# A change to a kernel

A Trainium2 kernel in Tile. Each change is traced through the code before it is run; then its result is given, and at the end why.

## The inputs

From the reference program:

~~~python
D_MODEL = 1024
BATCH = 1
SEQ = 512
DEPTH = 2
GRID_W = 64
CTX_LEN = 256
N_MIXERS = 3
Q_BLOCK = 128
ROPE_THETA = 10000.0
NORM_EPS = 1e-6
N_MOD = 6
MLA_HEADS = 8
MLA_Q_LORA = 512
MLA_KV_LORA = 256
MLA_NOPE = 128
MLA_ROPE = 64
MLA_V = 128
CONV_WIDTH = 3
CONV_DIM = D_MODEL
GQA_HEADS = 16
GQA_KV_HEADS = 8
GQA_HEAD_DIM = 128
MOE_GROUPS = 4
MOE_EXPERTS_PER_GROUP = 8
MOE_EXPERTS = MOE_GROUPS * MOE_EXPERTS_PER_GROUP
MOE_TOP_K = 2
MOE_FF = 512
MOE_BLOCK = 128
kernel_name = "hybrid_mla_conv_gqa_hier_moe_dit"
~~~

The reference program's inputs, by name, type and shape:

~~~text
x: float32 [1, 512, 1024]
c: float32 [1, 1024]
ctx: float32 [1, 256, 1024]
c_ctx: float32 [1024]
w_mod: float32 [2, 1024, 6144]
b_mod: float32 [2, 6144]
norm_mix_g: float32 [2, 1024]
norm_ffn_g: float32 [2, 1024]
mla_w_dq: float32 [1, 1024, 512]
mla_g_q: float32 [1, 512]
mla_w_uq: float32 [1, 512, 1536]
mla_w_dkv: float32 [1, 1024, 320]
mla_g_kv: float32 [1, 256]
mla_w_ukv: float32 [1, 256, 2048]
mla_w_o: float32 [1, 1024, 1024]
conv_w_in: float32 [1, 1024, 3072]
conv_w: float32 [1, 3, 1024]
conv_w_out: float32 [1, 1024, 1024]
gqa_w_qkv: float32 [0, 1024, 4096]
gqa_q_norm_g: float32 [0, 128]
gqa_k_norm_g: float32 [0, 128]
gqa_w_o: float32 [0, 2048, 1024]
moe_w_group: float32 [2, 1024, 4]
moe_b_group: float32 [2, 4]
moe_w_expert: float32 [2, 1024, 32]
moe_b_expert: float32 [2, 32]
moe_w_gate: float32 [2, 32, 1024, 512]
moe_w_up: float32 [2, 32, 1024, 512]
moe_w_down: float32 [2, 32, 512, 1024]
final_norm_g: float32 [1024]
~~~

## The kernel

This version passes the check below. Parts that the changes do not touch are left out, as marked.

~~~python
from contextlib import ExitStack
import numpy as np
import concourse.bass as bass
import concourse.tile as tile
from concourse import mybir
from concourse._compat import with_exitstack
F32 = mybir.dt.float32
F32R = mybir.dt.float32r
BF16 = mybir.dt.bfloat16
I32 = mybir.dt.int32
AF = mybir.ActivationFunctionType
ALU = mybir.AluOpType
AX = mybir.AxisListType.X
PSUM = bass.MemoryType.PSUM
P = 128
D = 1024
SEQ = 512
CTX = 256
NKEY = CTX + SEQ
DEPTH = 2
GRID_W = 64
HEADS = 8
ROPE = 64
NOPE = 128
QL = 512
KVL = 256
EXPERTS = 32
GROUPS = 4
PER = 8
FF = 512
SLOTS = 64
EPS = 1e-6
THETA = 10000.0
TILE = 2048
NTAB = 5
C_ID = 0
C_IOTA = C_ID + P
C_PIDX = C_IOTA + SEQ
C_TIDX = C_PIDX + 1
C_I8 = C_TIDX + 4
C_KEEP = C_I8 + PER
C_TRI = C_KEEP
C_COST = C_TRI + P
C_SINT = C_COST + 128
C_START = C_SINT + 128
C_COSQ = C_START
C_SINQ = C_COSQ + SEQ
C_PERM = C_SINQ + SEQ
C_ALL = C_PERM + P
# ... lines 50 to 74 left out
def backbone(ctx: ExitStack, tc: tile.TileContext, A, out):
    nc = tc.nc
    sync, act, dve, pool, pe = nc.sync, nc.scalar, nc.vector, nc.gpsimd, nc.tensor
    keep = ctx.enter_context(tc.tile_pool(name="keep", bufs=1))
    xq = ctx.enter_context(tc.tile_pool(name="xq", bufs=2))
    oz = ctx.enter_context(tc.tile_pool(name="oz", bufs=4))
    ws = ctx.enter_context(tc.tile_pool(name="ws", bufs=6))
    def wblk(name, dt=F32):
        return ws.tile([P, TILE], dt, tag="w", name=name)
    def ozblk(name, dt=F32R):
        return oz.tile([P, TILE], dt, tag="oz", name=name)
    def xblk(name, dt=F32):
        return xq.tile([P, TILE], dt, tag="x", name=name)
    def split(hi, lo, src, lo_engine=dve):
        act.copy(hi, src)
        lo_engine.tensor_sub(lo, src, hi.bitcast(F32))
    def mm3(o, ah, al, bh, bl, first, last):
        pe.matmul(o, ah, bh, start=first, stop=False)
        pe.matmul(o, ah, bl, start=False, stop=False)
        pe.matmul(o, al, bh, start=False, stop=last)
    st_kv = ExitStack()
    kv = st_kv.enter_context(tc.tile_pool(name="kv", bufs=1))
    st_c = ExitStack()
    cp_ = st_c.enter_context(tc.tile_pool(name="start", bufs=1))
    craw = cp_.tile([P, 2, 8], F32, name="craw")
    act.dma_start(craw[:, 0, :], A["c"][0].rearrange("(p j) -> p j", p=P))
    act.dma_start(craw[:, 1, :], A["c_ctx"].rearrange("(p j) -> p j", p=P))
    cond = cp_.tile([P, 8, 32], F32, name="cond")
# ... lines 103 to 105 left out
    lat = keep.tile([P, 8], F32, name="lat")
    dve.tensor_copy(lat, cond[:, :, 0])
    bcol, gcol = {}, {}
    def load_columns(l, pool_, eng):
        bcol[l] = pool_.tile([P, 6, 8], F32, name=f"bcol{l}{pool_.name}")
        gcol[l] = pool_.tile([P, 2, 8], F32, name=f"gcol{l}{pool_.name}")
        eng.dma_start(bcol[l], A["b_mod"][l].rearrange("(v p j) -> p v j", v=6, p=P))
        eng.dma_start(gcol[l][:, 0], A["norm_mix_g"][l].rearrange("(p j) -> p j", p=P))
        eng.dma_start(gcol[l][:, 1], A["norm_ffn_g"][l].rearrange("(p j) -> p j", p=P))
    def load_x(name, after_first=lambda: None):
        b = [xblk(f"{name}{i}") for i in range(2)]
        xs = [b[t // 2][:, t % 2 * D:(t % 2 + 1) * D] for t in range(4)]
        for t in range(4):
            sync.dma_start(xs[t], A["x"][0, t * P:(t + 1) * P])
            if t == 0:
                after_first()
        return xs
    kc = keep.tile([P, C_KEEP], F32, name="kc")
# ... lines 124 to 127 left out
    ones = keep.tile([P, P], F32, name="ones")
    dve.memset(ones, 1.0)
    nrm = keep.tile([P, 32], F32, name="nrm")
    cw = keep.tile([P, 3, 8], F32, name="cw")
    ones_b = keep.tile([P, P], BF16, name="ones_b")
    dve.memset(ones_b, 1.0)
    tri_b = keep.tile([P, P], BF16, name="tri_b")
    mcol = keep.tile([P, DEPTH, 6, 2, 8], F32, name="mcol")
    R = keep.tile([P, 4, EXPERTS, NTAB], BF16, name="R")
    posm = keep.tile([P, 4, EXPERTS], F32, name="posm")
    novi = keep.tile([1, EXPERTS], I32, name="novi")
    def mod_load(l, g, j, blk):
        wt = blk(f"wm{l}{g}{j}", F32)
        sync.dma_start(wt, A["w_mod"][l].rearrange("(p j) f -> p j f", j=8)[:, j, g * TILE:(g + 1) * TILE])
        return wt.rearrange("k (v p h q) -> k v h p q", v=2, p=P, h=2)
    def mod_product(mps, mv, j, first, last):
        for i in range(4):
            pe.matmul(mps[32 * i:32 * i + 32, :], cond[:, j, :], mv[:, i // 2, i % 2],
                      start=first, stop=last, tile_position=(0, 32 * i))
    def mod_finish(psum, macc, l, g):
        nr = 2 if (l, g) == (0, 0) else 1
        tps = psum.tile([P, 4, P], F32, tag="s1", name=f"mtp{l}{g}")
# ... lines 150 to 159 left out
    def mod_gain(l, v, nr):
        if v in (1, 4):
            for r in range(nr):
                c = mcol[:, l, v, r, :]
                dve.scalar_tensor_tensor(c, c, 1.0, gcol[l][:, 0 if v == 1 else 1, :], op0=ALU.add, op1=ALU.mult)
    def mod_steps(psum, wacc, l, v, h, blk, by_pool):
        mv = {}
        def load(n):
            mv[n] = blk(f"wm{l}{v}{h}{n}").rearrange("p (j f) -> p j f", j=4)
            sync.dma_start(mv[n], A["w_mod"][l].rearrange("(p j) f -> p j f", j=8)[
                :, 4 * n:4 * n + 4, v * D + h * 512:v * D + (h + 1) * 512])
        def step(j):
            w, c = mv[j // 4][:, j % 4], lat[:, j:j + 1]
            if j == 0:
                act.activation(wacc, w, AF.Identity, scale=c)
            elif by_pool:
                if j % 2:
                    dve.tensor_scalar_mul(w, w, c)
                else:
                    act.activation(w, w, AF.Identity, scale=c)
                pool.tensor_add(wacc, wacc, w)
            else:
                dve.scalar_tensor_tensor(wacc, w, c, wacc, op0=ALU.mult, op1=ALU.add)
        def finish():
            ps = psum.tile([P, 8], F32, tag="s1", name=f"mps{l}{v}{h}")
            wv = wacc.rearrange("k (p j) -> k p j", j=8)
            hs = slice(64 * h, 64 * h + 64)
            for j in range(8):
                pe.matmul(ps[hs, j:j + 1], wv[:, :, j], ones[:, :1], start=True, stop=True, tile_position=(0, 64 * h))
            dve.tensor_add(mcol[hs, l, v, 0, :], ps[hs], bcol[l][hs, v, :])
            if h:
                mod_gain(l, v, 1)
        return load, step, finish
    def diag_rows(diag, col):
        dve.tensor_mul(diag.rearrange("k (p j) -> k p j", j=8),
                       ident.unsqueeze(2).to_broadcast([P, P, 8]),
                       col.unsqueeze(1).to_broadcast([P, P, 8]))
    def rstd_of(sp, ss, n, dim, name, within=None):
        if within is None:
            v, s, r, t = (sp.tile([P, n], F32, tag=f"r{k}{n}", bufs=4 if k == "r" else 2, name=name + k) for k in "vsrt")
# ... lines 200 to 207 left out
        dve.tensor_mul(r, r, t)
        return r
    def sq_sum(dst, src, width, junk):
        act.activation(junk[:, :width], src, AF.Square, accum_out=dst)
    def norms(srcs, junk):
        r = []
        def start():
            act.activation(nrm[:, 31:], ones[:, :1], AF.Sqrt)
        def root(i):
            n, at = (3, 1)[i], 15 * i
            v = rstd_of(None, nrm[:, at:at + n], n, D, "", nrm[:, at + n:])
            r.extend(v[:, k:k + 1] for k in range(n))
        def step(i):
            at = 15 * (i // 3) + i % 3
            sq_sum(nrm[:, at:at + 1], srcs[i], D, junk(i))
            if i == 2:
                root(0)
        return r, start, step, lambda: root(1)
    def transposed(tp, src):
        v = src.rearrange("t (p j) -> t j p", j=8)
        for j in range(8):
            pe.transpose(tp[j // 4][:, j % 4, :], v[:, j, :], ident)
    gates = {(l, e, i): None for l in range(DEPTH) for e in range(EXPERTS) for i in range(4)}
    downs = {}
    def load_gates(l, n, blk):
        e, h, w = n // 4, n % 4 // 2, ("moe_w_gate", "moe_w_up")[n % 2]
        if e < EXPERTS:
            b = blk(f"gu{l}_{n}", F32).rearrange("p (j f) -> p j f", j=4)
            sync.dma_start(b, A[w][l, e].rearrange("(p j) f -> p j f", j=8)[:, 4 * h:4 * h + 4, :])
            gates[l, e, n % 4] = b
    def load_down(l, e):
        if e < EXPERTS:
            downs[l, e] = []
            for h in range(2):
                b = wblk(f"d{l}_{e}_{h}").rearrange("p (q f) -> p q f", q=2)
                sync.dma_start(b, A["moe_w_down"][l, e][256 * h:256 * h + 256].rearrange("(q p) f -> p q f", q=2))
                downs[l, e].append(b)
# ... lines 245 to 247 left out
        def load():
            for kh in range(2):
                raw = rawblk(f"wo{nm}{dh}{kh}")
                sync.dma_start(raw.rearrange("p (k f) -> p k f", k=4),
                               wv[:, 4 * kh:4 * kh + 4, dh * 512:(dh + 1) * 512])
                raws.append(raw)
        def make(kh, k):
            if k == 0:
                hi.append(blk(f"woh{nm}{dh}{kh}", F32R))
                lo.append(blk(f"wol{nm}{dh}{kh}", F32R))
            s = slice(k * 512, (k + 1) * 512)
            split(hi[kh][:, s], lo[kh][:, s], raws[kh][:, s], pool if k % 2 else dve)
# ... lines 260 to 263 left out
    def out_projection(psum, sp, l, hi, lo, halves, x, big, within, per_tile):
# ... lines 265 to 269 left out
        for dh in range(2):
            wh, wl = halves[dh]
            for t in range(4):
                ps = psum.tile([P, 512], F32, tag="s1", name=f"op{l}{dh}{t}")
                for k in range(8):
                    s = slice(k % 4 * 512, (k % 4 + 1) * 512)
                    mm3(ps, hi(k)[:, t * P:(t + 1) * P], lo(k)[:, t * P:(t + 1) * P],
                        wh[k // 4][:, s], wl[k // 4][:, s], k == 0, k == 7)
                    if k == 7:
                        within(dh, t)
                if n == 0:
                    for h in range(2):
                        gps = psum.tile([P, 512], F32, tag="s1", name=f"g1ps{l}{h}")
                        pe.matmul(gps, ones, diag[:, h * 512:(h + 1) * 512], start=True, stop=True)
                        act.copy(g1[:, h * 512:(h + 1) * 512], gps)
                tmp = opt[:, n % 4]
                n += 1
                dve.tensor_mul(tmp, ps, g1[:, dh * 512:(dh + 1) * 512])
                xs = x[t][:, dh * 512:(dh + 1) * 512]
                dve.tensor_add(xs, xs, tmp)
                per_tile(dh, t)
    def router_parts(psum, sp, l, x, big):
        NL = GROUPS + EXPERTS
        wr = sp.tile([P, 8, NL], F32, tag="wr", name=f"wr{l}")
        sync.dma_start(wr[:, :, :GROUPS], A["moe_w_group"][l].rearrange("(p j) f -> p j f", j=8))
        sync.dma_start(wr[:, :, GROUPS:], A["moe_w_expert"][l].rearrange("(p j) f -> p j f", j=8))
        bias = sp.tile([P, NL], F32, tag="bge", name=f"bge{l}")
        sync.dma_start(bias[:, :GROUPS], A["moe_b_group"][l].partition_broadcast(P))
        sync.dma_start(bias[:, GROUPS:], A["moe_b_expert"][l].partition_broadcast(P))
        lg = sp.tile([P, 4, NL], F32, tag="lg", name=f"lg{l}")
        shr = sp.tile([P, NL], F32, tag="shr", name=f"shr{l}")
        rs_ = sp.tile([P, 4, 8], F32, tag="rs", name=f"rs{l}")
        hold = {}
        tb = big(f"rtmp{l}")
        dve.memset(tb[:, :1], 0.0)
        fparts = [big(f"fp{l}{i}", BF16).rearrange("p (w f) -> p w f", w=4) for i in range(3)]
        def part(t, w):
            return (fparts[t][:, w] if t < 3 else fparts[w][:, 3]).rearrange("k (j p) -> k j p", j=8)
        def weights():
            ps = psum.tile([P, NL], F32, tag="s1", name=f"shp{l}")
            for j in range(8):
                pe.matmul(ps[:NL, 0:1], wr[:, j, :], mcol[:, l, 3, 0, j:j + 1], start=j == 0, stop=j == 7)
            dg = sp.tile([P, NL], F32, tag="shd", name=f"shd{l}")
            act.copy(dg[:NL, 0:1], ps[:NL, 0:1])
            dve.tensor_scalar_mul(dg[:NL], ident[:NL, :NL], dg[:NL, 0:1])
            for j in range(8):
                dve.tensor_scalar_mul(wr[:, j, :], wr[:, j, :], mcol[:, l, 4, 0, j:j + 1])
            hold["dg"] = dg
        def shifts():
            dg = hold["dg"]
            ps = psum.tile([P, NL], F32, tag="s1", name=f"shb{l}")
            pe.matmul(ps, ones[:NL, :], dg[:NL], start=True, stop=True)
            act.copy(shr, ps)
        def square(t):
            if t == 0:
                hold["xn"] = big(f"xn{l}").rearrange("p (b f) -> p b f", b=2)
                hold["fT"] = big(f"fT{l}").rearrange("p (b j t) -> p b j t", b=2, j=8)
            sq_sum(rs_[:, t, 0:1], x[t], D, tb[:, D:])
        def root(t):
            hold["r", t] = rstd_of(None, rs_[:, t, 0:1], 1, D, "", rs_[:, t, 1:])
        def scaled(t):
            dve.tensor_scalar_mul(hold["xn"][:, t % 2], x[t], hold["r", t])
        def parts_of(t, w):
            v = hold["xn"][:, t % 2].rearrange("k (p j) -> k j p", j=8)
            act.copy(part(t, w), v)
            if w < 2:
                pool.tensor_sub(v, v, part(t, w))
        def turn(t):
            hold[t] = [psum.tile([P, 4, P], F32, tag="s1", name=f"ftp{l}{t}{h}") for h in range(2)]
            transposed(hold[t], x[t])
        def turned(t):
            tp, fT = hold[t], hold["fT"][:, t % 2]
            act.copy(fT[:, :4], tp[0])
            dve.tensor_copy(fT[:, 4:], tp[1])
        def logits(t):
            fT = hold["fT"][:, t % 2]
            ps = psum.tile([P, P], F32, tag="s1", name=f"lgp{l}{t}")
            for j in range(8):
                pe.matmul(ps[:NL], wr[:, j, :], fT[:, j, :], start=j == 0, stop=j == 7)
            lT = sp.tile([P, P], F32, tag="lT", bufs=2, name=f"lT{l}{t}")
            act.copy(lT[:NL], ps[:NL])
            pt = hold["pt", t] = psum.tile([P, NL], F32, tag="s1", name=f"lgt{l}{t}")
            pe.transpose(pt, lT[:NL], ident[:NL, :NL])
        def logits_out(t):
            dve.scalar_tensor_tensor(lg[:, t, :], hold["pt", t], hold["r", t], shr, op0=ALU.mult, op1=ALU.add)
        def keep_clock(n):
            ps = psum.tile([P, 512], F32, tag="s1", name=f"idle{l}{n}")
            for i in range(n):
                pe.matmul(ps, ones_b, fparts[0][:, 0, :512], start=True, stop=True)
        def exp_tables():
            act.activation(nrm[:, 31:], ones[:, :1], AF.Exp)
        def route():
            at = [0]
            def new(*shape):
                n = int(np.prod(shape))
                v = tb[:, at[0]:at[0] + n]
                at[0] += n
                if len(shape) == 2:
                    v = v.rearrange("p (a b) -> p a b", b=shape[1])
                elif len(shape) == 3:
                    v = v.rearrange("p (a b c) -> p a b c", b=shape[1], c=shape[2])
                return v
            def wide(v, w):
                return v.unsqueeze(2).to_broadcast([P, v.shape[1], w])
            def parts2(v):
                return (v[:, :4 * GROUPS].rearrange("p (t g) -> p t g", g=GROUPS),
                        v[:, 4 * GROUPS:].rearrange("p (t e) -> p t e", e=PER))
            def tiled(v):
                return v[:, :, :GROUPS], v[:, :, GROUPS:].rearrange("p t (g e) -> p t g e", g=GROUPS)
            m = [new(4), new(4 * GROUPS)]
            rs = new(4 + 4 * GROUPS)
            rsum = [rs[:, :4], rs[:, 4:]]
            prob, sc = new(4 * NL), new(4 * NL)
            (gp, ep), (gs, es), lgs = parts2(prob), parts2(sc), tiled(lg)
            gq, gh, gk = new(4, GROUPS), new(4, GROUPS), new(4)
            q, o, k = new(4 * GROUPS, PER), [new(4 * GROUPS, PER), new(4 * GROUPS, PER)], m[1]
            ie = i8.unsqueeze(1).to_broadcast([P, 4 * GROUPS, PER])
            ig = i8[:, :GROUPS].unsqueeze(1).to_broadcast([P, 4, GROUPS])
            def deep(v):
                return v.rearrange("p (t g) e -> p t g e", g=GROUPS)
            def each(f, *vs):
                for i in range(2):
                    f(i, (GROUPS, PER)[i], *[v[i] for v in vs])
            keep_clock(34)
            dve.tensor_reduce(m[0], lgs[0], axis=AX, op=ALU.max)
            dve.tensor_reduce(m[1].rearrange("p (t g) -> p t g", g=GROUPS), lgs[1], axis=AX, op=ALU.max)
            dve.tensor_sub(gp, lgs[0], wide(m[0], GROUPS))
            dve.tensor_sub(deep(ep), lgs[1], deep(wide(m[1], PER)))
            act.activation(prob, prob, AF.Exp)
            parts_of(2, 2)
            parts_of(3, 1)
            parts_of(3, 2)
            pr = (gp, ep)
            each(lambda i, w, p: dve.tensor_reduce(rsum[i], p, axis=AX, op=ALU.add), pr)
            dve.reciprocal(rs, rs)
            each(lambda i, w, p: dve.tensor_mul(p, p, wide(rsum[i], w)), pr)
            bt = bias.unsqueeze(1).to_broadcast([P, 4, NL])
            dve.tensor_add(gs, gp, bt[:, :, :GROUPS])
            dve.tensor_add(es.rearrange("p (t g) e -> p t (g e)", g=GROUPS), ep.rearrange("p (t g) e -> p t (g e)", g=GROUPS),
                           bt[:, :, GROUPS:])
            dve.tensor_reduce(m[0], gs, axis=AX, op=ALU.max)
            dve.tensor_reduce(m[1], es, axis=AX, op=ALU.max)
# ... lines 412 to 419 left out
            dve.tensor_mul(gq, gp, gh)
            dve.scalar_tensor_tensor(es, o[0], -1e30, es, op0=ALU.mult, op1=ALU.add)
            dve.tensor_reduce(m[1], es, axis=AX, op=ALU.max)
            dve.tensor_tensor(q, es, wide(m[1], PER), op=ALU.is_lt)
            dve.scalar_tensor_tensor(q, q, 100.0, ie, op0=ALU.mult, op1=ALU.add)
            dve.tensor_reduce(k, q, axis=AX, op=ALU.min)
            dve.tensor_tensor(o[1], ie, wide(k, PER), op=ALU.is_equal)
            dve.tensor_add(q, o[0], o[1])
            asg = sp.tile([P, 4, EXPERTS], BF16, tag="asg", name=f"asg{l}")
            ghe = gh.unsqueeze(3).to_broadcast([P, 4, GROUPS, PER])
            dve.tensor_mul(asg.rearrange("p t (g e) -> p t g e", g=GROUPS), deep(q), ghe)
            pp = psum.tile([P, 4, EXPERTS], F32, tag="s1", name=f"pp{l}")
            for t in range(4):
                for u in range(t + 1):
                    pe.matmul(pp[:, t, :], tri_b if u == t else ones_b, asg[:, u, :], start=u == 0, stop=u == t)
            cp = psum.tile([1, EXPERTS], F32, tag="s1", name=f"cp{l}")
            for u in range(4):
                pe.matmul(cp, ones_b[:, :1], asg[:, u, :], start=u == 0, stop=u == 3)
            keep_clock(10)
            dve.tensor_reduce(gk, gq, axis=AX, op=ALU.add)
            w = [new(4, GROUPS), new(4, GROUPS)]
            for i in range(2):
                dve.tensor_mul(q, ep, o[i])
                dve.tensor_reduce(w[i].rearrange("p t g -> p (t g)"), q, axis=AX, op=ALU.add)
            p1 = new(4, EXPERTS)
            dve.scalar_tensor_tensor(p1, pp, 1.0, asg, op0=ALU.add, op1=ALU.mult)
            dve.tensor_scalar_add(posm, p1, -1.0)
            cs = new(EXPERTS)[:1]
            act.copy(cs, cp)
            def rest():
                ws_ = new(4, GROUPS)
                dve.tensor_add(ws_, w[0], w[1])
                dve.reciprocal(ws_, ws_)
                dve.tensor_mul(ws_, ws_, gh)
                dve.tensor_mul(ws_, ws_, wide(gk, GROUPS))
                for i in range(2):
                    dve.tensor_mul(w[i], w[i], ws_)
# ... lines 457 to 466 left out
                dve.tensor_scalar(th[:, :1], th[:, :1], 0.0, float(SLOTS // 2), op0=ALU.mult, op1=ALU.add)
                dve.tensor_tensor(cmp, cs.unsqueeze(2).to_broadcast([1, EXPERTS, PER]),
                                  th.unsqueeze(1).to_broadcast([1, EXPERTS, PER]), op=ALU.is_gt)
                dve.tensor_reduce(cs, cmp, axis=AX, op=ALU.add)
                dve.tensor_copy(novi, cs)
# ... lines 472 to 474 left out
    def moe(l, x, big, part, weights, start, step, ahead=lambda i: None):
        with ExitStack() as st:
            psum = st.enter_context(tc.tile_pool(name=f"mps{l}", bufs=1, space=PSUM))
            mp = st.enter_context(tc.tile_pool(name=f"mp{l}", bufs=1))
            tA, tB = ozblk(f"mA{l}", F32), ozblk(f"mB{l}", F32)
            xTs = [tA[:, i * 1024:(i + 1) * 1024].rearrange("p (j s) -> p j s", j=8) for i in range(2)]
            yst = mp.tile([P, 2, 512], F32R, name=f"yst{l}")
            ohs = mp.tile([P, 512], F32R, name=f"ohs{l}")
# ... lines 483 to 486 left out
            tab = mp.tile([P, EXPERTS + 1, 2], F32, name=f"tab{l}")
            tabh = mp.tile([P, EXPERTS, 2], F32, name=f"tabh{l}")
            sel = mp.tile([P, 2], F32, name=f"sel{l}")
            NB = 2
            def wgt(name, dt):
                return ozblk(name, dt) if int(name.split("_")[1]) % 11 > 8 else big(name, dt)
            def onehot(pos, first, nb, tag):
                pt = mp.tile([P, 4, nb, SLOTS], BF16, tag=f"pt{nb}", bufs=nb, name=f"pt{l}_{tag}")
                dve.tensor_tensor(pt, pos.unsqueeze(3).to_broadcast([P, 4, nb, SLOTS]),
                                  iota[:, first:first + SLOTS].unsqueeze(1).unsqueeze(1).to_broadcast([P, 4, nb, SLOTS]),
                                  op=ALU.is_equal)
                return pt
            def table(pt, r, nb, c0, tag):
                tb = psum.tile([P, nb, NTAB], F32, tag="xt", name=f"tb{l}_{tag}")
                for i in range(nb):
                    for t in range(4):
                        for h in range(2):
                            pe.matmul(tb[64 * h:64 * h + 64, i, :], pt[:, t, i, :], r[:, t, i, :],
                                      start=t == 0, stop=t == 3, tile_position=(0, 64 * h))
                cc = slice(c0, c0 + nb)
                dve.tensor_reduce(tab[:, cc, 0], tb[:, :, 0:2], axis=AX, op=ALU.add)
                dve.tensor_scalar_add(tab[:, cc, 0], tab[:, cc, 0], 4096.0)
                dve.tensor_reduce(tab[:, cc, 1], tb[:, :, 2:5], axis=AX, op=ALU.add)
            def fetch(pt, dst, js, tag, evac=True, bank="xt"):
                xt = psum.tile([P, len(js), NB * SLOTS], F32, tag=bank, name=f"xt{l}_{tag}_{js[0]}")
# ... lines 512 to 516 left out
                def out_():
                    for j in js:
                        act.activation(dst[:, j, :], xt[:, j - js[0], :], AF.Identity,
                                       bias=mcol[:, l, 3, 0, j:j + 1], scale=mcol[:, l, 4, 0, j:j + 1])
# ... lines 521 to 523 left out
            def gate_up(xT, e, n, gu, between, sl=sl):
                c = FF * n // P
                for j in range(8):
                    for s in range(2):
                        w = gates[l, e, j // 4 * 2 + s]
                        for h in range(P // n):
                            pe.matmul(gu[n * h:n * h + n, s, :], xT[:, j, :n], w[:, j % 4, c * h:c * h + c],
                                      start=j == 0 and s == 0, stop=j == 7 and s == 1, tile_position=(0, n * h))
                    if j in between:
                        between[j]()
                act.activation(sl[:, :c], gu[:, 0, :], AF.Silu)
                dve.tensor_mul(sl[:, :c], sl[:, :c], gu[:, 1, :])
            def h_T(n, tag, sl=sl, hT=hT):
                c = FF * n // P
                tp = psum.tile([P, 256], F32, tag="ht", name=f"htp{l}_{tag}")[:, :c]
                for q in range(c // P):
                    pe.transpose(tp[:, q * P:(q + 1) * P], sl[:, q * P:(q + 1) * P], ident)
                act.copy(hT[:, :c], tp)
            def down(e, n, y, hT=hT):
                d = downs[l, e]
                for i in range(2):
                    for k in ((i, i + 2) if n == SLOTS else (i,)):
                        for h in range(2):
                            for u in (range(1) if n == SLOTS else range(2)):
                                at = 64 * h + n * u
                                s = k % 2 * P + k // 2 * 64 if n == SLOTS else n * (2 * u + k)
                                r = k // 2 if n == SLOTS else u
                                pe.matmul(y[at:at + n, :], hT[:, s:s + n], d[r][:, k % 2, 512 * h:512 * h + 512],
                                          start=k == 0, stop=k == (3 if n == SLOTS else 1), tile_position=(0, at))
            def weighted(y, tw, onehots=True, lo_engine=pool):
                dve.scalar_tensor_tensor(ys, y, tw[:, 1:2], g2, op0=ALU.mult, op1=ALU.mult)
                y0, y1 = yst[:, 0], yst[:, 1]
                act.copy(y0[:64], ys[:64])
                act.copy(y1[64:], ys[64:])
                if onehots:
                    dve.tensor_scalar(ohs, iota, tw[:, 0:1], None, op0=ALU.is_equal)
                lo_engine.tensor_sub(y0[64:], ys[:64], y0[:64].bitcast(F32))
                lo_engine.tensor_sub(y1[:64], ys[64:], y1[64:].bitcast(F32))
            def combine(ns, tag):
                for n in ns:
                    t, h = n // 2, n % 2
                    cps = psum.tile([P, 512], F32, tag="c", bufs=3, name=f"c{l}_{tag}_{n}")
                    pe.matmul(cps, ohs[:, t * P:(t + 1) * P], yst[:, h], start=True, stop=True)
                    xs = x[t][:, 512 * h:512 * h + 512]
                    dve.tensor_add(xs, xs, cps)
            def block(e, pos, first, tag):
                pt = onehot(pos, first, 1, tag)
                xr = psum.tile([P, 512], F32, tag="xt", name=f"xr{l}_{tag}")
# ... lines 572 to 578 left out
                tx = psum.tile([P, 4, 2, SLOTS], F32, tag="ht", name=f"tx{l}_{tag}")
# ... lines 580 to 587 left out
                for q in range(2):
                    c = slice(q * P, (q + 1) * P)
                    gu = psum.tile([P, 2, P], F32, tag="o" if q == 0 else "c", bufs=1 if q == 0 else 3, name=f"gu{l}_{tag}{q}")
# ... lines 591 to 599 left out
                y = psum.tile([P, 512], F32, tag="ht", name=f"y{l}_{tag}")
                dve.tensor_scalar(ohs, iota, tab[:, EXPERTS, 0:1], None, op0=ALU.is_equal)
                for q in range(2):
                    c = slice(q * P, (q + 1) * P)
                    tp = psum.tile([P, P], F32, tag="xt", name=f"htp{l}_{tag}{q}")
# ... lines 605 to 620 left out
                for q, c in enumerate(cs):
                    for t in range(4):
                        cps = psum.tile([P, 2, 256], F32, tag="c", bufs=3, name=f"c{l}_{tag}_{t}{q}")
                        for h in range(2):
                            pe.matmul(cps[:, h], ohs[:, t * P:(t + 1) * P], yst[:, h, c], start=True, stop=True)
                        xs = x[t].rearrange("k (h f) -> k h f", h=2)[:, :, c]
                        dve.tensor_add(xs, xs, cps)
            def further(e, nv):
                with tc.If(nv > 2):
                    block(e, posm[:, :, e:e + 1], 2 * SLOTS, f"p{e}")
                    with tc.If(nv > 3):
                        po = mp.tile([P, 4, 1], F32, tag="po", name=f"po{l}_{e}")
                        dve.tensor_scalar_add(po, posm[:, :, e:e + 1], -float(2 * SLOTS))
                        with tc.For_i(3, nv, 1):
                            dve.tensor_scalar_add(po, po, -float(SLOTS))
                            block(e, po, 0, f"q{e}")
            pts = {}
            def tables(b):
                es = slice(b * NB, (b + 1) * NB)
                pts[b] = onehot(posm[:, :, es], 0, NB, f"b{b}")
                def rest(n=0):
                    table(pts[b], R[:, :, es, :], NB, b * NB, f"b{b}n{n}")
                    for g in range(4):
                        dve.tensor_copy(tabh[32 * g:32 * g + 32, es], tab[64 * (g // 2):64 * (g // 2) + 32, es])
                return rest
# ... lines 646 to 654 left out
            def first(n):
                rest(n)
                rest1(n)
                gps = psum.tile([P, 512], F32, tag="c", bufs=3, name=f"g2ps{l}n{n}")
                for h in range(2):
                    pe.matmul(gps[64 * h:64 * h + 64, :], ones[:, :64], diag[:, h * 512:(h + 1) * 512],
                              start=True, stop=True, tile_position=(0, 64 * h))
                act.copy(g2, gps)
            def expert(e, n, y):
# ... lines 664 to 673 left out
                gu = psum.tile([P, 2, 256], F32, tag="gu", name=f"gu{l}_{e}_{n}")[:, :, :FF * n // P]
# ... lines 675 to 684 left out
            def expert2(e, y):
# ... lines 686 to 690 left out
                def next_(js):
                    if more:
                        fetch(pts[b + 1], xTs[(b + 1) % 2], js, f"b{b + 1}o{e}")
                next_(range(j0, j0 + 2))
                for h, bank in enumerate(("o", "ht")):
                    xt = psum.tile([P, 4, SLOTS], F32, tag=bank, name=f"xo{l}_{e}{h}")
# ... lines 697 to 713 left out
                gate_up(xTo, e, SLOTS, psum.tile([P, 2, 256], F32, tag="gu", name=f"guo{l}_{e}"), between, slo)
                dve.tensor_scalar(ohs, iota, tab[:, EXPERTS, 0:1], None, op0=ALU.is_equal)
                yo = psum.tile([P, 512], F32, tag="xt", name=f"yo{l}_{e}")
                def down_o():
                    down(e, SLOTS, yo, hTo)
                    weighted(yo, tab[:, EXPERTS], False)
                between = {1: lambda: h_T(SLOTS, f"{e}o", slo, hTo), 3: down_o,
                           6: lambda: combine(range(3), f"{e}o"), 7: lambda: combine(range(3, 6), f"{e}o")}
                gate_up(xTs[b % 2][:, :, SLOTS * i:SLOTS * i + SLOTS], e, SLOTS,
                        psum.tile([P, 2, 256], F32, tag="o", name=f"gup{l}_{e}"), between)
# ... lines 724 to 727 left out
            for e in range(EXPERTS):
                b = e // NB
                nv = nc.values_load(novi[0:1, e:e + 1], min_val=0, max_val=SEQ // SLOTS)
                y = psum.tile([P, 512], F32, tag="y", name=f"y{l}_{e}")
                with tc.If(nv > 1) as large:
                    expert2(e, y)
                    further(e, nv)
                with large.Else():
                    with tc.If(nv > 0) as many:
                        expert(e, SLOTS, y)
                    with many.Else():
                        expert(e, SLOTS // 2, y)
                if e % 2 and b + 2 < EXPERTS // NB:
                    tables(b + 2)()
                weighted(y, sel, True, dve if e == EXPERTS - 1 else pool)
                if e == EXPERTS - 1:
                    start()
                    ahead(2)
                    for t in range(4):
                        combine((2 * t, 2 * t + 1), e)
                        if t:
                            step(t - 1)
                    step(3)
                for n in range(4 * e + 11, 4 * e + 15):
                    load_gates(l, n, wgt)
                load_down(l, e + 3)
                if EXPERTS - 3 <= e < EXPERTS - 1:
                    ahead(e - EXPERTS + 3)
    QW = NOPE + ROPE
    KW = KVL + ROPE
    scale = float(QW ** -0.5)
    st_ps = ExitStack()
    psum_ = st_ps.enter_context(tc.tile_pool(name="ps0", bufs=1, space=PSUM))
    class _PS:
        def __init__(self, p, n2, n1):
            self.p, self.n = p, {"s2": n2, "s1": n1}
        def tile(self, shape, dt, tag, name):
            return self.p.tile(shape, dt, tag=tag, name=name, bufs=self.n[tag])
    ps0 = _PS(psum_, 1, 6)
    ckT = [kv.tile([P, 2, NKEY], F32R, name=f"ckT{i}") for i in range(2)]
    kA = kv.tile([P, NKEY], F32R, name="kA")
    kB = kv.tile([P, NKEY], F32R, name="kB")
    kq = kv.tile([P, C_ALL - C_START], F32, name="kq")
    rq = kv.tile([P, 2, 4], F32, name="rq")
    cqT = [xblk(f"cqT{i}", F32R).rearrange("p (j t) -> p j t", j=4) for i in range(2)]
    raws, uq, ukv = {}, {}, {}
    def load_pair(hp):
        a, b = wblk(f"wu{hp}")[:, :8 * QW], wblk(f"wk{hp}")[:, :1024]
        sync.dma_start(a.rearrange("p (j f) -> p j f", j=4),
                       A["mla_w_uq"][0].rearrange("(j p) f -> p j f", p=P)[:, :, hp * 2 * QW:(hp + 1) * 2 * QW])
        sync.dma_start(b.rearrange("p (j f) -> p j f", j=2),
                       A["mla_w_ukv"][0].rearrange("(j p) f -> p j f", p=P)[:, :, hp * 512:(hp + 1) * 512])
        raws[hp] = (a, b)
    def split_q(hp):
        a = raws[hp][0]
        uH, uL = wblk(f"uH{hp}", F32R)[:, :8 * QW], wblk(f"uL{hp}", F32R)[:, :8 * QW]
        av = a.rearrange("p (j h c) -> p j h c", j=4, h=2)
        uH, uL = (x.rearrange("p (j g c) -> p j g c", j=4, g=3) for x in (uH, uL))
        for j in range(4):
            split(uH[:, j, 2, :].rearrange("p (h c) -> p h c", h=2), uL[:, j, 2, :].rearrange("p (h c) -> p h c", h=2),
                  av[:, j, :, NOPE:], dve)
            split(uH[:, j, 0:2, :], uL[:, j, 0:2, :], av[:, j, :, :NOPE], pool)
        uq[hp] = (uH, uL)
    def split_kv(hp):
        b = raws[hp][1]
        kvS = wblk(f"kvS{hp}", F32R)
        for j in range(2):
            s = slice(j * 512, (j + 1) * 512)
            split(kvS[:, s], kvS[:, 1024 + j * 512:1024 + (j + 1) * 512], b[:, s], dve)
        ukv[hp] = kvS.rearrange("p (w j h s c) -> p w j h s c", w=2, j=2, h=2, s=2)
    with st_c:
# ... lines 799 to 803 left out
        gq = sp.tile([P, 4], F32, name="gq")
# ... lines 805 to 819 left out
        ks = sp.tile([P, C_START - C_KEEP], F32, name="ks")
        sync.dma_start(ks, A["consts"][:, C_KEEP:C_START])
        sync.dma_start(kq, A["consts"][:, C_START:])
        gkv = sp.tile([P, KVL], F32, name="gkv")
        sync.dma_start(gkv, A["mla_g_kv"][0].partition_broadcast(P))
        def eblk(name, dt=F32R):
            return sp.tile([P, TILE], dt, tag="e", bufs=4, name=name)
        xTl = sp.tile([P, 8, SEQ], F32, name="xTl")
        xTc = eblk("xTc", F32).rearrange("p (j t) -> p j t", j=8)
        junk = sp.tile([P, D], F32, name="junk")
        dve.tensor_copy(R[:, :, :, 0], kc[:, C_PIDX:C_PIDX + 1].unsqueeze(1).to_broadcast([P, 4, EXPERTS]))
        dve.tensor_copy(R[:, :, :, 1], kc[:, C_TIDX:C_TIDX + 4].unsqueeze(2).to_broadcast([P, 4, EXPERTS]))
        xsrc = x0 + [cx[:, 0], cx[:, 1]]
        xss, xr, xtp = [], [], []
        def x_square(i):
            xss.append(sp.tile([P, 1], F32, tag="xss", bufs=4, name=f"xss{i}"))
            sq_sum(xss[i], xsrc[i], D, junk)
        def x_root(i):
            xr.append(rstd_of(sp, xss[i], 1, D, f"xr{i}"))
        def x_turn(i):
            v = xsrc[i].rearrange("t (p j) -> t j p", j=8)
            xtp.append([ps0.tile([P, 4, P], F32, tag="s1", name=f"xtp{i}{h}") for h in range(2)])
            for j in range(8):
                pe.transpose(xtp[i][j // 4][:, j % 4, :], v[:, j, :], ident)
        def x_turned(i):
            for h, eng in ((0, act.copy), (1, dve.tensor_copy)):
                dst = xTl[:, :, i * P:(i + 1) * P] if i < 4 else xTc[:, :, (i - 4) * P:(i - 3) * P]
                eng(dst[:, 4 * h:4 * h + 4], xtp[i][h])
# ... lines 848 to 860 left out
        mps = ps0.tile([P, 512], F32, tag="s1", name="mps00")
        macc = sp.tile([P, P, 4], F32, name="macc")
# ... lines 863 to 877 left out
        def mod_x(raw, r, j):
            dve.tensor_scalar(raw, raw, mcol[:, 0, 1, r, j:j + 1], mcol[:, 0, 0, r, j:j + 1], op0=ALU.mult, op1=ALU.add)
        def split_wk(j):
            split(wkS[j // 3][:, 0, j % 3], wkS[j // 3][:, 1, j % 3], wdkv[j // 4][:, j % 4], pool)
        def split_wq(j):
            if j % 2 == 0:
                wqS.append(eblk(f"wqS{j // 2}").rearrange("p (w j f) -> p w j f", w=2, j=2))
            split(wqS[j // 2][:, 0, j % 2], wqS[j // 2][:, 1, j % 2], wdq[j // 4][:, j % 4], pool)
        ckv = [ps0.tile([P, 512], F32, tag="s1", name=f"ckv{t}")[:, :KW] for t in range(2)]
        def ckv_mm(t, j):
            if t < 2:
                a, b = aHc[:, j, t * P:(t + 1) * P], aLc[:, j, t * P:(t + 1) * P]
            else:
                u = slice((t - 2) * P, (t - 1) * P)
                a, b = aHl[j // 4][:, j % 4, u], aLl[j // 4][:, j % 4, u]
            mm3(ckv[t], a, b, wkS[j // 3][:, 0, j % 3], wkS[j // 3][:, 1, j % 3], j == 0, j == 7)
        kpe = sp.tile([P, 6, 2, ROPE], F32, name="kpe")
        ckn = {}
        def ckv_norm(ts_):
            ss = sp.tile([P, 2], F32, tag="ss2", bufs=2, name=f"ckss{ts_[0]}")
            for i, t in enumerate(ts_):
                ckn[t] = sp.tile([P, KVL], F32, tag="cn", bufs=4, name=f"ckn{t}")
                sq_sum(ss[:, i:i + 1], ckv[t][:, :KVL], KVL, ckn[t])
            r = rstd_of(sp, ss, 2, KVL, f"ckr{ts_[0]}")
            for i, t in enumerate(ts_):
                dve.scalar_tensor_tensor(ckn[t], ckv[t][:, :KVL], r[:, i:i + 1], gkv, op0=ALU.mult, op1=ALU.mult)
            for t in ts_:
                k_rope(t, ckv[t])
        def k_rope(t, o):
# ... lines 907 to 909 left out
            else:
# ... lines 911 to 914 left out
                tm = sp.tile([P, 4, 2, 16], F32, tag="ktm", bufs=2, name=f"ktm{t}")
# ... lines 916 to 923 left out
        def ckv_T(t):
            tp = ps0.tile([P, 2, 2 * P], F32, tag="s1", name=f"cktp{t}")
            for i in range(2):
                for j in range(2):
                    pe.transpose(tp[:, j, i * P:(i + 1) * P], ckn[t + i][:, j * P:(j + 1) * P], ident)
            ts_ = slice(t * P, (t + 2) * P)
            return ckT[0][:, :, ts_], ckT[1][:, :, ts_], tp
# ... lines 931 to 942 left out
        lat2 = ps0.tile([P, 2, 512], F32, tag="s2", name="ckvl")
        ckv += [lat2[:, i, :KW] for i in range(2)]
        ckv += [ps0.tile([P, 512], F32, tag="s1", name=f"ckv{t}")[:, :KW] for t in (4, 5)]
        cq = [ps0.tile([P, 512], F32, tag="s1", name=f"cq{m}") for m in range(4)]
        def cq_mm(m, j):
            ms = slice(m * P, (m + 1) * P)
            mm3(cq[m], wqS[j // 2][:, 0, j % 2, ms], wqS[j // 2][:, 1, j % 2, ms],
                aHl[j // 4][:, j % 4, :], aLl[j // 4][:, j % 4, :], j == 0, j == 7)
        sqq = [sp.tile([P, SEQ], F32, tag="sqq", bufs=4, name=f"sqq{m}") for m in range(4)]
        def cq_evac(m):
            act.activation(cqT[0][:, m, :], cq[m], AF.Identity, scale=gq[:, m:m + 1])
            act.activation(sqq[m], cq[m], AF.Square)
            dve.scalar_tensor_tensor(cqT[1][:, m, :], cq[m], gq[:, m:m + 1], cqT[0][:, m, :].bitcast(F32),
                                     op0=ALU.mult, op1=ALU.subtract)
            if m:
                dve.tensor_add(sqq[0], sqq[0], sqq[m])
# ... lines 959 to 990 left out
        kps = ps0.tile([P, D], F32, tag="s2", name="kps")
# ... lines 992 to 997 left out
        rps = ps0.tile([P, 4], F32, tag="s1", name="rps")
        for t in range(4):
            pe.matmul(rps[:, t:t + 1], sqq[0][:, t * P:(t + 1) * P], ones[:, :1], start=True, stop=True)
        r = rstd_of(sp, rps, 4, QL, "cqr")
        act.activation(nrm[:, 31:], ones[:, :1], AF.Exp)
        for i in range(2):
            dve.tensor_scalar(rq[:, i], r, scale * (1 - 2 * i), 0.0, op0=ALU.mult, op1=ALU.add)
    with tc.tile_pool(name="att", bufs=1) as sp:
        cosq = kq[:, C_COSQ - C_START:C_COSQ - C_START + SEQ]
        sinq = kq[:, C_SINQ - C_START:C_SINQ - C_START + SEQ]
        permr = sp.tile([P, P], F32R, name="permr")
        wacc = sp.tile([P, 512], F32, name="wacc")
# ... lines 1010 to 1012 left out
        def q_nope(h):
            uH, uL = uq[h // 2]
            ps = ps0.tile([P, SEQ], F32, tag="s1", name=f"q{h}")
            for j in range(4):
                mm3(ps, uH[:, j, h % 2, :], uL[:, j, h % 2, :], cqT[0][:, j, :], cqT[1][:, j, :], j == 0, j == 3)
            qn[h] = sp.tile([P, 2, SEQ], F32R, tag="qn", bufs=2, name=f"qn{h}")
            split(qn[h][:, 0], qn[h][:, 1], ps)
        def q_rope(hp):
            uH, uL = uq[hp]
            ps = ps0.tile([P, SEQ], F32, tag="s1", name=f"qrp{hp}")
            for j in range(4):
                mm3(ps, uH[:, j, 2, :], uL[:, j, 2, :],
                    cqT[0][:, j, :], cqT[1][:, j, :], j == 0, j == 3)
            rr = sp.tile([P, 2, SEQ], F32R, tag="rr", name=f"rr{hp}")
            split(rr[:, 0], rr[:, 1], ps)
            rot = sp.tile([P, 2, SEQ], F32, tag="rot", name=f"rot{hp}")
            dve.tensor_mul(rot[:, 0], ps, cosq)
            return rr, rot
        def q_swap(hp, rr, rot):
            sw = ps0.tile([P, SEQ], F32, tag="s1", name=f"sw{hp}")
            pe.matmul(sw, permr, rr[:, 0], start=True, stop=False)
            pe.matmul(sw, permr, rr[:, 1], start=False, stop=True)
            dve.tensor_mul(rot[:, 1], sw, sinq)
            rt = rot[:, 0]
            dve.tensor_add(rt, rt, rot[:, 1])
            q = sp.tile([P, 3, SEQ], F32R, tag="qr", bufs=2, name=f"qr{hp}")
# ... lines 1039 to 1045 left out
        def values(hp, n):
            kvS = ukv[hp]
            if n == 0:
                for h in range(2):
                    vS[2 * hp + h] = sp.tile([P, 2, 6, P], F32R, tag="v", bufs=3, name=f"v{hp}{h}")
            ps = ps0.tile([P, 2, 2, P], F32, tag="s1", name=f"v{hp}_{n}")
            for i in range(2):
                tt = slice((2 * n + i) * P, (2 * n + i + 1) * P)
                for j in range(2):
                    mm3(ps[:, i], ckT[0][:, j, tt], ckT[1][:, j, tt], kvS[:, 0, j, :, 1, :], kvS[:, 1, j, :, 1, :], j == 0, j == 1)
            for h in range(2):
                v = vS[2 * hp + h]
                split(v[:, 0, 2 * n:2 * n + 2], v[:, 1, 2 * n:2 * n + 2], ps[:, :, h])
        def keys(h):
            kvS = ukv[h // 2]
            kT[h] = sp.tile([P, 2, NKEY], F32R, tag="kT", bufs=2, name=f"kT{h}")
            for lo_, hi_ in ((0, 512), (512, NKEY)):
                kps = ps0.tile([P, 512], F32, tag="s1", name=f"k{h}{lo_}")[:, :hi_ - lo_]
                for j in range(2):
                    mm3(kps, kvS[:, 0, j, h % 2, 0, :], kvS[:, 1, j, h % 2, 0, :],
                        ckT[0][:, j, lo_:hi_], ckT[1][:, j, lo_:hi_], j == 0, j == 1)
                split(kT[h][:, 0, lo_:hi_], kT[h][:, 1, lo_:hi_], kps)
        cols = (slice(0, 512), slice(512, NKEY))
        prob, pT = {}, {}
        def scores(u):
# ... lines 1071 to 1075 left out
            s = ps0.tile([P, D], F32, tag="s2", name=f"s{u}")
# ... lines 1077 to 1083 left out
        def greatest(u, s):
            m = sp.tile([P, 1], F32, tag="m", bufs=2, name=f"m{u}")
            dve.tensor_reduce(m, s[:, :NKEY], axis=AX, op=ALU.max)
            dve.tensor_mul(m, m, rq[:, 1, u % 4:u % 4 + 1])
            return m
        def soft(u, s, m):
            p = sp.tile([P, NKEY], F32, tag="p", bufs=3, name=f"p{u}")
            sm = sp.tile([P, 1], F32, tag="sm", bufs=2, name=f"sm{u}")
            act.activation(p, s[:, :NKEY], AF.Exp, bias=m, scale=rq[:, 0, u % 4:u % 4 + 1], accum_out=sm)
            prob[u] = (p, sm)
        diags = (posm.rearrange("p t e -> p (t e)"), sp.tile([P, P], F32, name="diag"))
        def normalize(u):
            sm = prob[u][1]
            dve.reciprocal(sm, sm)
            d = diags[u % 2]
            dve.tensor_scalar_mul(d, ident, sm)
            prob[u] = (prob[u][0], d)
        def prob_T(u):
            if u % 2 == 0:
                pT[u // 2] = sp.tile([P, 2, 6, 256], F32R, tag="pT", name=f"pT{u // 2}")
# ... lines 1104 to 1107 left out
            for k3 in range(2):
                tp = ps0.tile([P, 3, P], F32, tag="s1", name=f"ptp{u}{k3}")
                for k in range(3):
                    pe.matmul(tp[:, k, :], p[:, (3 * k3 + k) * P:(3 * k3 + k + 1) * P], d, start=True, stop=True)
                out_.append((t[:, 0, 3 * k3:3 * k3 + 3, qq], t[:, 1, 3 * k3:3 * k3 + 3, qq], tp))
            return out_
        def attend(f):
            h = f // 2
            if h % 2 == 0 and f % 2 == 0:
                oT[h // 2] = ozblk(f"oT{h // 2}").rearrange("p (w h t) -> p w h t", w=2, h=2)
            av = ps0.tile([P, 256], F32, tag="s1", name=f"av{f}")
            for k in range(6):
                mm3(av, vS[h][:, 0, k, :], vS[h][:, 1, k, :], pT[f][:, 0, k, :], pT[f][:, 1, k, :], k == 0, k == 5)
            hf = slice(f % 2 * 256, (f % 2 + 1) * 256)
            return oT[h // 2][:, 0, h % 2, hf], oT[h // 2][:, 1, h % 2, hf], av
        side = {u: [] for u in range(34)}
        hold = {}
        def rope_a(hp):
            hold[hp] = q_rope(hp)
        def rope_b(hp):
            q_swap(hp, *hold[hp])
# ... lines 1129 to 1143 left out
        waccs = (wacc, iota)
        halves = [mod_steps(ps0, waccs[i % 2], *lv, i % 2, wblk, True)
                  for i, lv in enumerate((l, v) for l, v in [(0, v) for v in range(2, 6)] + [(1, v) for v in range(2)]
                                         for _ in range(2))]
# ... lines 1148 to 1189 left out
    ps0 = _PS(st_ps.enter_context(tc.tile_pool(name="psb", bufs=1, space=PSUM)), 0, 8)
    sync.dma_start(iota, A["consts"][:, C_IOTA:C_IOTA + SEQ])
    bigp = ctx.enter_context(tc.tile_pool(name="big", bufs=12))
    def big(name, dt=F32):
        return bigp.tile([P, TILE * 4 // mybir.dt.size(dt)], dt, tag="blk", name=name)
# ... lines 1195 to 1200 left out
        def within(dh, t):
            if dh == 1:
                if t:
                    turn(t - 1)
                if t > 1:
                    logits(t - 2)
# ... lines 1207 to 1245 left out
    with tc.tile_pool(name="sm0", bufs=1) as sp:
# ... lines 1247 to 1251 left out
    def load_in(mq, s):
        for h in range(2):
            raw = wblk(f"wi{mq}{s}{h}")
            sync.dma_start(raw.rearrange("p (j f) -> p j f", j=4),
                           win[:, 4 * h:4 * h + 4, s * D + mq * 512:s * D + (mq + 1) * 512])
            raws[mq, s, h] = raw.rearrange("p (j m c) -> p j m c", j=4, m=4)
    def split_in(mm, s, first=dve):
        w = big(f"wis{mm}{s}", F32R).rearrange("p (w j c) -> p w j c", w=2, j=8)
        for h in range(2):
            split(w[:, 0, 4 * h:4 * h + 4], w[:, 1, 4 * h:4 * h + 4], raws[mm // 4, s, h][:, :, mm % 4, :],
                  pool if h else first)
        ws_parts[mm, s] = w
    def ahead(i):
        load_in(0, (1, 2, 0)[i])
        if i == 2:
            split_in(0, 1, pool)
# ... lines 1268 to 1270 left out
    with tc.tile_pool(name="ps1", bufs=1, space=PSUM) as psum_:
        ps1 = _PS(psum_, 0, 8)
        with tc.tile_pool(name="sm1", bufs=1) as sp:
# ... lines 1274 to 1278 left out
            def scaling(i):
                nd[i] = sp.tile([P, P], F32, tag="nd", bufs=4, name=f"nd{i}")
                dve.tensor_scalar_mul(nd[i], ident, ry[i])
            def turn(i):
                v = x1[i].rearrange("t (p j) -> t j p", j=8)
                if i % 2 == 0:
                    tps[i // 2] = [ps1.tile([P, 2, 256], F32, tag="s1", name=f"ytp{i}{k}") for k in range(4)]
                for j in range(8):
                    pe.matmul(tps[i // 2][j // 2][:, j % 2, i % 2 * P:i % 2 * P + P], v[:, j, :], nd[i], start=True, stop=True)
            def turned(q):
                ts = slice(2 * q * P, (2 * q + 2) * P)
# ... lines 1290 to 1313 left out
            wacc = sp.tile([P, 512], F32, name="wacc1")
            def load_half(i):
                halves[i] = mod_steps(ps1, wacc, 1, 2 + i // 2, i % 2, big, False)
                for n in range(2):
                    halves[i][0](n)
            load_half(0)
            for mm in range(8):
# ... lines 1321 to 1327 left out
                for s in (1, 2, 0):
                    cps[s] = ps1.tile([P, SEQ], F32, tag="s1", name=f"bcu{mm}{s}")
                def product(s, j):
                    w = ws_parts[mm, s]
                    mm3(cps[s], w[:, 0, j], w[:, 1, j], aH[j // 4][:, j % 4, :], aL[j // 4][:, j % 4, :], j == 0, j == 7)
# ... lines 1333 to 1354 left out
                z = sp.tile([P, SEQ], F32, tag="z", name=f"z{mm}")
                act.copy(z, cps[1])
                cu = sp.tile([P, SEQ + 2], F32, tag="cu", name=f"cu{mm}")
# ... lines 1358 to 1366 left out
        with tc.tile_pool(name="sm1b", bufs=1) as sp:
# ... lines 1368 to 1372 left out
    def begin():
        sync.dma_start(fgr, A["final_norm_g"].partition_broadcast(P))
        start()
# ... lines 1376 to 1382 left out
_INS = ["x", "c", "ctx", "c_ctx", "w_mod", "b_mod", "norm_mix_g", "norm_ffn_g", "mla_w_dq", "mla_g_q", "mla_w_uq",
        "mla_w_dkv", "mla_g_kv", "mla_w_ukv", "mla_w_o", "conv_w_in", "conv_w", "conv_w_out", "moe_w_group",
        "moe_b_group", "moe_w_expert", "moe_b_expert", "moe_w_gate", "moe_w_up", "moe_w_down", "final_norm_g"]
_OUTS = [((1, SEQ, D), "float32")]
def kernel(**inputs):
# ... lines 1388 to 1391 left out
    for name in _INS:
        a = np.ascontiguousarray(inputs[name])
        arrays[f"in_{name}_dram"] = a
        args[name] = nc.dram_tensor(f"in_{name}_dram", a.shape, mybir.dt.from_np(a.dtype), kind="ExternalInput").ap()
    k = _constants()
    arrays["consts_dram"] = k
    args["consts"] = nc.dram_tensor("consts_dram", k.shape, F32, kind="ExternalInput").ap()
    outs = [nc.dram_tensor(f"out_{i}_dram", s, mybir.dt.from_np(np.dtype(d)), kind="ExternalOutput").ap()
# ... lines 1400 to 1406 left out
~~~

## The check

Each version is built for the chip and then run in the instruction-level simulator with its race detector on. The run must end, and the outputs must be finite and agree with the reference within bounds. A version can fail by a data race, a semaphore race, a deadlock, NaN or inf, wrong values, a read of memory that it has not written, or a refusal by the build. The simulator fills memory that was never written with NaN and refuses most reads of bytes that still belong to an earlier tile. Tile gives a tile its slot at its first write; tiles of one tag take their slots in the order in which the code first writes them, while other ready work may be reordered; a deadlock over slots is found when the kernel is built. The race detector takes semaphore waits and drains, with what follows from them, as order. Queue order serves between TensorE's matmuls and transposes, except in the row-tile case below; on another engine it does not order a compute instruction's write after an earlier compute instruction's read, whatever the distance. It also counts as data races, when nothing orders them, two engines on one PSUM bank and 32-partition quadrant, reads included; two matmuls from different row tiles of one tiling mode into one bank and quadrant; and two Pool instructions in which different Q7 cores both read or both write the same 16 partitions, the cores being counted from each operand's start partition. A wait on an engine's compute instruction covers its earlier compute instructions. Most reads of SBUF or PSUM bytes last written under another tensor's name are refused, padding included.

## Change 1, to the kernel above

~~~diff
--- before.py
+++ after.py
@@ -223,6 +223,10 @@
             if i == 2:
                 root(0)
         return r, start, step, lambda: root(1)
+    def keep_clock(psum, tag, n, name):
+        ps = psum.tile([P, 512], F32, tag=tag, name=f"idle{name}")
+        for i in range(n):
+            pe.matmul(ps, ones_b, R.rearrange("p t e n -> p (t e n)")[:, :512], start=True, stop=True)
     def transposed(tp, src):
         v = src.rearrange("t (p j) -> t j p", j=8)
         for j in range(8):
@@ -352,10 +356,6 @@
             pe.transpose(pt, lT[:NL], ident[:NL, :NL])
         def logits_out(t):
             dve.scalar_tensor_tensor(lg[:, t, :], hold["pt", t], hold["r", t], shr, op0=ALU.mult, op1=ALU.add)
-        def keep_clock(n):
-            ps = psum.tile([P, 512], F32, tag="s1", name=f"idle{l}{n}")
-            for i in range(n):
-                pe.matmul(ps, ones_b, fparts[0][:, 0, :512], start=True, stop=True)
         def exp_tables():
             act.activation(nrm[:, 31:], ones[:, :1], AF.Exp)
         def route():
@@ -390,7 +390,7 @@
             def each(f, *vs):
                 for i in range(2):
                     f(i, (GROUPS, PER)[i], *[v[i] for v in vs])
-            keep_clock(34)
+            keep_clock(psum, "s1", 34, f"a{l}")
             dve.tensor_reduce(m[0], lgs[0], axis=AX, op=ALU.max)
             dve.tensor_reduce(m[1].rearrange("p (t g) -> p t g", g=GROUPS), lgs[1], axis=AX, op=ALU.max)
             dve.tensor_sub(gp, lgs[0], wide(m[0], GROUPS))
@@ -435,7 +435,7 @@
             cp = psum.tile([1, EXPERTS], F32, tag="s1", name=f"cp{l}")
             for u in range(4):
                 pe.matmul(cp, ones_b[:, :1], asg[:, u, :], start=u == 0, stop=u == 3)
-            keep_clock(10)
+            keep_clock(psum, "s1", 10, f"b{l}")
             dve.tensor_reduce(gk, gq, axis=AX, op=ALU.add)
             w = [new(4, GROUPS), new(4, GROUPS)]
             for i in range(2):
@@ -745,9 +745,11 @@
                     ahead(2)
                     for t in range(4):
                         combine((2 * t, 2 * t + 1), e)
+                        keep_clock(psum, "o", 2, f"c{l}{t}")
                         if t:
                             step(t - 1)
                     step(3)
+                    keep_clock(psum, "o", 8, f"d{l}")
                 for n in range(4 * e + 11, 4 * e + 15):
                     load_gates(l, n, wgt)
                 load_down(l, e + 3)
~~~

### Trace

1. The hunks, in order.
- Hunk 1 adds an outer `keep_clock(psum, tag, n, name)`: one PSUM tile `[P, 512]` F32, and `n` matmuls whose moving operand is columns 0..511 of the flattened `R`.
- Hunk 2 removes the inner `keep_clock(n)`, whose moving operand was `fparts[0][:, 0, :512]`.
- Hunk 3 makes the first call in `route` use tag `"s1"`, 34 matmuls, reading `R`.
- Hunk 4 does the same for the second call in `route`, 10 matmuls.
- Hunk 5 adds five calls in `moe` at `e == EXPERTS - 1`, on tag `"o"` of pool `mps{l}`: four of 2 matmuls, one of 8.

2. Legality of the new operand. `R` is `keep.tile([P, 4, EXPERTS, NTAB], BF16)`, so each partition has 4 × 32 × 5 = 640 bf16 elements. The view `p (t e n)` is contiguous and 512 ≤ 640, so the read stays in the row. `ones_b` is `[P, P]` BF16, the same dtype. The output is 128 × 512 fp32, 2 KiB per partition, exactly one bank. Both inputs are in SBUF and the output is in PSUM, which suits TensorE. `ones_b` is written by `dve.memset(ones_b, 1.0)` at the top of `backbone`.

3. Which elements of `R` are read? The flat index is t × 160 + e × 5 + n.
- Indices 0..159 are t = 0, every e, n = 0..4.
- Indices 160..479 are t = 1 and 2 in full.
- Indices 480..511 are t = 3: e = 0..5 in full (480..509), then e = 6, n = 0 and 1.

Index 2 is already (t = 0, e = 0, n = 2). Planes n = 2, 3, 4 make up 3 × 96 × 1 + 3 × 6 = 306 of the 512 columns.

4. Who writes `R` before the first call, `keep_clock(psum, "s1", 34, "a0")`? The printed writes are in the start block:
- `dve.tensor_copy(R[:, :, :, 0], kc[:, C_PIDX:C_PIDX + 1]...)`
- `dve.tensor_copy(R[:, :, :, 1], kc[:, C_TIDX:C_TIDX + 4]...)`

They fill planes 0 and 1 only. The tile's declaration has no memset beside it: the lines from `ones` to `novi` are printed without a gap, and only `ones` and `ones_b` are set there.

5. What do planes 2..4 hold? In `table`, `dve.tensor_reduce(tab[:, cc, 1], tb[:, :, 2:5], axis=AX, op=ALU.add)` sums them, and `weighted` multiplies `y` by `tw[:, 1:2]`. They are therefore the routing weight of each token and expert, in three bf16 parts. That weight comes from `w[i]`, finished in `rest` by `dve.tensor_mul(w[i], w[i], ws_)`. `w` is itself created by `w = [new(4, GROUPS), new(4, GROUPS)]`, after both `keep_clock` calls of `route`. The lines that store the parts are left out (457 to 466 of `rest`); other gaps in the start block are not shown either. The printed data flow still fixes the order: the values depend on the softmax that starts with `dve.tensor_reduce(m[0], lgs[0], ...)`, the line after the first call.

6. Layer 0, run by hand. `route` reaches `keep_clock(..., 34, "a0")`. Tile derives dependencies from the accesses traced so far: for `R` these are the two copies of step 4. The later weight writes become writes after this read, so they wait for the matmuls and cannot come first on any schedule. Matmul i = 0 then streams column 2 of `R`, bytes 4..5 of each partition, which no printed line has written. The same holds for i = 1..33 and for the ten matmuls of `"b0"`. The old operand, `fparts[0][:, 0, :512]`, is `part(0, 0)`, written by `act.copy(part(t, w), v)` in `parts_of`; `route` itself only issues the late parts (2, 2), (3, 1), (3, 2). The replacement trades a written operand for a partly unwritten one.

7. How does that read show? `keep` is the first pool entered, has `bufs=1` and lives for the whole kernel, so no earlier tile is seen to own these bytes: the rule on bytes of another tensor's name has little to catch. The bytes are plainly never written and hold the NaN fill. The product `ones_b.T @ R` sums over partitions, so each unwritten column gives NaN on all 128 output partitions of `idlea0`. No printed line reads an idle tile. Could the NaN leak to a later user of the bank? Later groups on `"s1"`, such as `pp` with `start=u == 0` and `cp` with `start=u == 0`, open with the first-matmul flag. The Trainium skill, PSUM — Partial Sum Buffer, states that such a matmul clears the written-bits of the bank on its quadrants and that later matmuls overwrite where the bit is clear. `pp[:, t, :]` is written in full on 128 partitions before `p1` reads it, so the output is not reached by this route. The check still lists both a read of unwritten memory and a NaN on the way as failures, and the first matmul commits both at once: it takes NaN in and puts NaN out.

8. Layer 1. By then `rest` of layer 0 has stored the planes under the name `R`, so `"a1"` and `"b1"` read finite values. The layer-1 writes are ordered after these reads by Tile's dependency tracking.

9. Hunk 5, tag `"o"`. The tag exists already: `gu` in `block` with `bufs=1`, `xo` with `bank = "o"`, and `gup` in `expert2`. Count of banks in `mps{l}`: xt, gu, ht, y, o one each and c three, 8 in all. PSUM tiles are padded to a bank and the new tile is 2 KiB, so the count stays 8. The pool default `bufs=1` matches.

10. Slot order on `"o"` at e = 31. The earlier users named in step 9 sit inside the `tc.If` block, whose instructions are not interleaved with those outside. `idlec{l}0` takes the slot after `combine((0, 1), e)`; its only accessors are its 2 matmuls, so it is released without waiting on another engine. Tiles c1, c2, c3 and d follow, each waiting only for TensorE work before it. No cycle forms. The neighbours on TensorE are the `cps` matmuls on tag `"c"`, in other banks, all full 128-row tiles, for which queue order serves. `R` is fully written here, since `table` has consumed `R[:, :, es, :]` for every b.

11. Hunk 2 drops only the read of `fparts[0]` by the idle matmuls. That removes a dependency of TensorE on ScalarE's copy; no data consumer relied on it, because each has its own tracked dependency.

12. Weighing. Hunk 5 and the build limits close. The one fault is the first idle matmul of layer 0 reading planes 2..4 of `R` before any printed write, on every schedule. The version survives only if an unseen line initialises those planes, or if a NaN in a discarded PSUM tile is tolerated. Between the two labels, the simulator's stated handling of never-written memory is a NaN fill, with refusal kept for bytes of an earlier tile, so the failure is expected to surface as NaN at that matmul, with a refused read as the second candidate.

Verdict before the run: it produces NaN or inf (chance of passing: 17 in 100).

### Result

The version read memory that it had not written, or went out of bounds.

~~~text
RuntimeError: Attempt to read data for sbuf tensor R_100 (id: 18) accessed memory that's partially uninitialized
~~~

## Trying a fix

Step 6 found this fault. `R_100` is the tile `R`, "partially uninitialized" because planes 2 to 4 lack a write before `idlea0`. A memset beside the declaration supplies them for every idle call and keeps the 512-column operand; the message shows a refusal, not a NaN.

~~~diff
--- before.py
+++ after.py
@@ -135,4 +135,5 @@
     mcol = keep.tile([P, DEPTH, 6, 2, 8], F32, name="mcol")
     R = keep.tile([P, 4, EXPERTS, NTAB], BF16, name="R")
+    dve.memset(R, 0.0)
     posm = keep.tile([P, 4, EXPERTS], F32, name="posm")
     novi = keep.tile([1, EXPERTS], I32, name="novi")
~~~

The memset writes all 640 elements per partition before any reader; Tile orders the copies into planes 0 and 1 and the later weight stores after it. It adds no tile, so slot counts and space stay the same. The remaining risk is a fault behind the first one, in the new tiles on tag "o" at the last expert, where left-out lines of `expert` also matter. Step 10 finds no cycle there, so a pass is likely. Chance of passing: 90 in 100.

The patched version passed the check.

The pass confirms that `R` lacked a full write before its first idle read; the patched version was not run on a chip. With the memset every column streamed is defined, and the whole change is kept. It adds one VectorE instruction, and the copies into planes 0 and 1 must follow it. Since no printed line reads an idle tile, the zeros change no value that the printed code uses: the patch satisfies the simulator's rule on unwritten memory and mends no wrong output. Filling only `R[:, :, :, 2:]` beside the declaration would be a narrower mend, which was not run.

## Why change 1 failed

The rule comes from the message: a matmul's read of partly uninitialized SBUF is refused at the read, even when no one uses the result. Before the change the idle matmuls streamed `fparts[0][:, 0, :512]`, which `parts_of` writes.

On a chip (not run) likely only the checker objects: no printed line reads an idle tile, and the Trainium skill, PSUM — Partial Sum Buffer, states that a group opened with the first-matmul flag overwrites what the bank held in the elements it writes.

The trace in hindsight. The forecast of failure and its cause were right, but the manner was wrong: NaN was ranked first, and the read was refused. Steps 3, 4 and 6 decided it; 640, 306 and 8 banks recount correctly.

Step 7, "it takes NaN in and puts NaN out", is false: the simulator stops at the read. Step 12, "expected to surface as NaN at that matmul", is false for the same reason. So are step 7's claim that each unwritten column gives NaN in `idlea0` and step 12's premise, "refusal kept for bytes of an earlier tile": the message refuses uninitialized bytes too.

Steps 5 and 8 rested on left-out lines of `rest`. The result settles the first doubt of step 12: no unseen line initialises all that is read. The second, whether a NaN in a discarded PSUM tile is tolerated, was never reached. The patched version keeps the tag `"o"` calls, consistent with steps 9 and 10.

To carry over. When a filler matmul gets a new operand, list who writes every column it reads before its earliest call, in the first layer. The simulator refuses a matmul's read of partly unwritten SBUF at the read itself, even when the output is discarded.
